# A change to a kernel

A Trainium2 kernel in raw Bass. Each change is traced through the code before it is run; then its result is given, and at the end why.

## The inputs

From the reference program:

~~~python
D_MODEL = 1024
BATCH = 1
SEQ = 1024
DEPTH = 1
DEC_BATCH = 1
DEC_SEQ = 64
PAST_LEN = 256
CHUNK = 64
MIX_WIDTH = D_MODEL
RWKV_WIDTH = MIX_WIDTH // 2
RWKV_HEAD = 64
RWKV_HEADS = RWKV_WIDTH // RWKV_HEAD
DECAY_LORA = 32
AAA_LORA = 32
GATE_LORA = 64
GLA_WIDTH = MIX_WIDTH - RWKV_WIDTH
GLA_HEADS = 4
GLA_DV = GLA_WIDTH // GLA_HEADS
GLA_DK = GLA_DV // 2
GLA_KEY_WIDTH = GLA_HEADS * GLA_DK
GLA_GATE_RANK = 16
GLA_TAU = 16.0
RWKV_PROJ = 3 * RWKV_WIDTH + DECAY_LORA + AAA_LORA + GATE_LORA
GLA_PROJ = 2 * GLA_KEY_WIDTH + GLA_WIDTH + GLA_GATE_RANK + GLA_WIDTH
IN_PROJ = RWKV_PROJ + GLA_PROJ
N_GROUPS = 4
EXPERTS_PER_GROUP = 4
N_EXPERTS = N_GROUPS * EXPERTS_PER_GROUP
TOP_K = 2
D_EXPERT = 512
RMS_EPS = 1e-6
LNX_EPS = 64e-5
kernel_name = "rwkv7_gla_hier_moe_streaming_step"
~~~

The reference program's inputs, by name, type and shape:

~~~text
x_prompt: float32 [1, 1024, 1024]
x_sample: float32 [1, 64, 1024]
c_prompt: float32 [1, 1024]
c_sample: float32 [1, 1024]
state_rwkv_shift: float32 [1, 1, 1664]
state_rwkv_wkv: float32 [1, 1, 8, 64, 64]
state_gla_kv: float32 [1, 1, 4, 64, 128]
w_ada: float32 [1, 1024, 6144]
b_ada: float32 [1, 6144]
norm1_g: float32 [1, 1024]
norm2_g: float32 [1, 1024]
w_in: float32 [1, 1024, 3216]
mu_shift: float32 [1, 1664]
w0: float32 [1, 512]
w_decay_up: float32 [1, 32, 512]
a0: float32 [1, 512]
w_a_up: float32 [1, 32, 512]
w_g_up: float32 [1, 64, 512]
k_k: float32 [1, 512]
k_a: float32 [1, 512]
r_k: float32 [1, 8, 64]
lnx_w: float32 [1, 512]
lnx_b: float32 [1, 512]
w_gla_gate_up: float32 [1, 16, 256]
b_gla_gate: float32 [1, 256]
gla_norm_g: float32 [1, 512]
w_out: float32 [1, 1024, 1024]
w_router_group: float32 [1, 1024, 4]
b_router_group: float32 [1, 4]
w_router_expert: float32 [1, 1024, 16]
b_router_expert: float32 [1, 16]
w_expert_gate: float32 [1, 16, 1024, 512]
w_expert_up: float32 [1, 16, 1024, 512]
w_expert_down: float32 [1, 16, 512, 1024]
w_ada_final: float32 [1024, 2048]
b_ada_final: float32 [2048]
normf_g: float32 [1024]
~~~

## The kernel

This version passes the check below. Parts that the changes do not touch are left out, as marked.

~~~python
from contextlib import ExitStack
import concourse.bass as bass
from concourse import mybir
F32 = mybir.dt.float32
I32 = mybir.dt.int32
U32 = mybir.dt.uint32
ALU = mybir.AluOpType
ACT = mybir.ActivationFunctionType
AX_X = mybir.AxisListType.X
P = 128
D = 1024
KT = D // P
# ... lines 13 to 18 left out
NJ = RW // P
# ... lines 20 to 23 left out
DE = 512
# ... lines 25 to 41 left out
NBO = max((2 * T - sum(S_MAIN + tail_of(p) for p in range(k)) + k * (S_OVER - 1)) // S_OVER for k in range(2, NE + 1))
NBO += -NBO % 8
NPASS = NBO // 2
NTILE = T_OVER + NPASS
RMS_EPS, LNX_EPS = 1e-6, 64e-5
DECAY_SCALE = -0.6065306597126334
F_A, F_B, F_K, F_R, F_V, F_WG, F_BG = [NJ * i for i in range(7)]
# ... lines 49 to 54 stand in the diff
for _name, _n in (("mu", 13), ("w0", 4), ("a0", 4), ("kk", 4), ("ka", 4), ("rk", 4), ("lw", 4), ("lb", 4),
                  ("bg", 2), ("gn", 4), ("n1", 8), ("sh", 13)):
    PC[_name] = _rows
    _rows += _n
NPAR = _rows
def build(nc, a, o, debug=None):
    ctx = ExitStack()
    with ctx:
# ... lines 63 to 68 left out
        d = {
            "scores": dram("block_scores", (2, 16, 4 * DIAG)),
            "inverse": dram("block_inverse", (2, 64, 256)),
            "mod": dram("mod_rows", (2, 8 * D)),
            "feat": dram("feature_major", (F_TILES * P, T)),
            "x1": dram("x_after_mixer", (T, D)),
            "h2": dram("moe_input", (T, D)),
            "y": dram("expert_rows", (NTILE * P, D)),
        }
        banks = ctx.enter_context(nc.psum_tensor("banks", [P, 8 * 512], F32))
        psum = [banks[:, 512 * i:512 * i + 512] for i in range(8)]
        c = {
            "ident": sb("ident", [P, P]), "ones": sb("ones", [P, P]), "headones": sb("headones", [P, P]),
            "after": sb("after", [P, P]),
# ... lines 83 to 87 left out
            "cT": sb("cT", [P, KT, 32]),
# ... lines 89 to 103 left out
        with nc.sbuf_tensor("feats0", [P, F_TILES, P], F32) as feats0:
# ... lines 105 to 110 left out
        with nc.sbuf_tensor("final_rows", [P, 2, 3, D], F32) as final_rows:
# ... lines 112 to 120 left out
def substitution(pool, U, N, V, part, strict, ident, m, then, last):
    G_ = pool
    then(G_.tensor_tensor(N[0:m], U[0:m], strict[0:m], ALU.mult))
    then(G_.tensor_tensor(V[0:m], N[0:m], ident[0:m], ALU.add))
    for r in range(14, 0, -1):
        shape = [m, r, 15 - r]
        to = part[0:m, 0:r * (15 - r)].rearrange("p (s t) -> p s t", s=r)
        rows = V[0:m, 0:r, r + 1:16]
        then(G_.tensor_tensor(to, N[0:m, 0:r, r:r + 1].to_broadcast(shape), V[0:m, r:r + 1, r + 1:16].to_broadcast(shape), ALU.mult))
        add = G_.tensor_tensor(rows, rows, to, ALU.add)
# ... lines 131 to 133 left out
def keep_running(pe, bank, ident, count):
    for _ in range(count):
        pe.matmul(bank[:, 0:P], ident[:, :], ident[:, :], start=True, stop=True)
def over4(mask):
    return mask.unsqueeze(1).to_broadcast([mask.shape[0], 4, mask.shape[1]])
def need(eng, sem, value):
    if not isinstance(value, int) or value > 0:
        eng.wait_ge(sem, value)
def reg(eng, value):
    return value if isinstance(value, int) else eng.to_reg(value)
def modulation_block(nc, a, d, c, psum):
    with nc.cleanup_on_exit(), ExitStack() as ctx:
# ... lines 146 to 152 left out
        cs = sb("cs", [2, D])
        ce = sb("ce", [2, D])
        cT = c["cT"]
        prow = sb("prow", [P, P])
        xin = sb("xin", [P, NT, D])
        sq = sb("sq", [P, D])
# ... lines 159 to 182 left out
        mod_done = sem("mod_done")
# ... lines 184 to 218 left out
        def _(pool):
            nc.gpsimd.memset(cT[:, :, :], 0.0).then_inc(cT_zeroed, 1)
# ... lines 221 to 230 left out
            nc.gpsimd.affine_select(out=c["ident"][:, :], in_=c["ones"][:, :], pattern=[[1, P]], compare_op=ALU.is_equal,
# ... lines 232 to 243 left out
            for g in range(2):
                for q in range(4):
                    pool.dma_start(brow[32 * q:32 * q + 32, g, :], a["b_ada"][:, 1024 * g + 256 * q:1024 * g + 256 * q + 256].to_broadcast([32, 256])).then_inc(b_loaded, 16)
# ... lines 247 to 254 left out
        def _(pe):
            pe.wait_ge(ident_made, 1)
            pe.wait_ge(c_step, 4)
            for k in range(KT):
                mm = pe.transpose(psum[6][:, 2 * k:2 * k + 2], cs[:, k * P:(k + 1) * P], c["ident"][0:2, 0:2])
            mm.then_inc(c_turned, 1)
            pe.wait_ge(cT_ready, 1)
            def x_tile(n):
                m = rows_of(n)
                pe.wait_ge(xn_ready, n + 1)
                for h in range(2):
                    need(pe, x_read[h], n - 1)
                    for q in range(4):
                        mm = pe.transpose(x_b[n % 2][h][:, q * P:q * P + m], xin[0:m, n, (4 * h + q) * P:(4 * h + q + 1) * P],
                                          c["ident"][0:m, 0:m])
                    mm.then_inc(x_turned[h], 1)
            def mod_group(g):
                for q in range(KT):
                    if q % 4 == 0:
                        pe.wait_ge(w_loaded[g][q // 4], 16)
                    for r in range(4):
                        mm = pe.matmul(mod_b[g][32 * r:32 * r + 32, 0:256], cT[:, q, :], W[:, g, q, 256 * r:256 * r + 256],
                                       start=q == 0, stop=q == KT - 1)
                mm.then_inc(mod_done, 1)
            def turn_row(g):
                pe.wait_ge(row_ready, g + 1)
                for h in range(2):
                    mm = pe.transpose(row_b[g][:, P * h:P * h + P], modrow[:, g, P * h:P * h + P], c["ident"][:, :])
# ... lines 283 to 286 left out
            pe.transpose(psum[7][:, 0:NPAR], prow[0:NPAR, :], c["ident"][0:NPAR, 0:NPAR]).then_inc(p_turned, 1)
# ... lines 288 to 293 left out
        def _(act):
# ... lines 295 to 302 left out
            def rstd_of(n):
# ... lines 304 to 308 left out
                nc.scalar.activation(rstd[0:m, n:n + 1], ss[0:m, n:n + 1], ACT.Ln, scale=1.0 / D, bias=eps[0:m, :]).then_inc(log_ready, 1)
# ... lines 310 to 327 left out
        def _(dve):
# ... lines 329 to 332 left out
            nc.vector.tensor_copy(cT[:, :, 0:2], psum[6][:, 0:2 * KT].rearrange("p (k b) -> p k b", b=2)).then_inc(cT_ready, 1)
# ... lines 334 to 355 left out
            for half in range(2):
                q = slice(64 * half, 64 * half + 64)
                nc.vector.tensor_copy(c["ident64"][q, :], c["ident"][q, q]).then_inc(mask_step, 1)
# ... lines 359 to 361 left out
            for half in range(2):
                q = slice(64 * half, 64 * half + 64)
                nc.vector.tensor_tensor(c["level"][q, :, :], c["level"][q, :, :], c["after"][q, q].unsqueeze(1).to_broadcast([64, 2, 64]), ALU.mult).then_inc(mask_step, 1)
            dve.wait_ge(mask_step, 13)
            dve.wait_ge(b_loaded, 128)
            for g in range(2):
                dve.wait_ge(mod_done, g + 1)
# ... lines 369 to 376 left out
def projection_block(nc, a, d, c, banks):
    with nc.cleanup_on_exit(), ExitStack() as ctx:
        sems = {}
        def sg(name):
            if name not in sems:
                sems[name] = nc.alloc_semaphore(name=name)
            return sems[name]
# ... lines 384 to 390 left out
        w_mod = c["feats0"][:, 0:32, :].rearrange("p (k r) n -> p k (r n)", k=KT)
        b_mod = sb("b_mod", [P, P])
        mod = sb("mod", [P, P])
# ... lines 394 to 416 left out
        w_fin = a["w_ada_final"].rearrange("(k p) n -> p k n", p=P)
        b_fin = a["b_ada_final"].rearrange("(l n) -> l n", l=1)
        feat = d["feat"]
        q0, k0, v0, r0 = RP, RP + GK, RP + 2 * GK, RP + 2 * GK + GV
        g0 = r0 + GR
        GLA = {"dg": ("k", 5, r0),
               "q0": ("r", 5, q0), "k0": ("v", 6, k0), "va0": ("k", 6, v0), "vb0": ("r", 6, v0 + P), "ga0": ("v", 7, g0), "gb0": ("k", 7, g0 + P),
               "va1": ("r", 7, v0 + 2 * P), "q1": ("v", 8, q0 + P), "k1": ("k", 8, k0 + P), "ga1": ("r", 8, g0 + 2 * P), "gb1": ("v", 9, g0 + 3 * P),
               "vb1": ("k", 9, v0 + 3 * P)}
        block = ctx.enter_context(nc.Block())
# ... lines 427 to 437 stand in the diff
        def of_row(buf, i, rows=slice(0, P), at=0):
            if i == 0:
                return buf[rows, at:at + 704].rearrange("p (c t) -> p c t", c=2)
            return buf[rows, at + 704:at + T]
        def tiles(ap):
            return ap[:, X1].rearrange("p (n t) -> p n t", t=P)
# ... lines 444 to 446 left out
        def _(sp):
            def w_load(n, at, m=P):
                sp.dma_start(W[n][:, :, 0:m], w_in[:, :, bass.ds(at, m)]).then_inc(sg("w_loaded_" + n), 16)
            def gla_load(name):
                slot, use, at = GLA[name]
                sp.wait_ge(sg(slot + "_done"), use - 1)
# ... lines 453 to 461 stand in the diff
                need(sp, sg("g_done"), j)
                for lo, hi, name in ((0, 32, "w_decay_up"), (32, 64, "w_a_up"), (64, 128, "w_g_up")):
                    sp.dma_start(up[lo:hi, :], a[name][0][:, bass.ds(j * P, P)]).then_inc(sg("up_loaded"), 16)
            sp.sem_inc(sg("w_loaded_v"), 16)
            w_load("k", RW)
            w_load("r", 0)
# ... lines 468 to 474 left out
            for j in range(NJ):
                mod_load(j, 0)
# ... lines 477 to 481 left out
                else:
                    gla_load("dg")
                    gla_load("q0")
                mod_load(j, 1)
                if j < NJ - 1:
                    sp.wait_ge(sg("v_done"), j + 2)
# ... lines 488 to 496 stand in the diff
                sp.wait_ge(sg("made_" + n), ready)
                sp.dma_start(feat[row * P:row * P + P, :], out[n][:, :]).then_inc(sg(f"last_{n}_stored"), 16)
# ... lines 499 to 505 stand in the diff
            fetch(0, F_QD)
            store("K", F_KI + 1, NJ + 2)
            store("W", F_SG + 2, NJ + 2)
            for n in "AR":
                sp.wait_ge(sg("stored_" + n), 16 * (NJ + 2))
            for n in "BK":
# ... lines 512 to 522 left out
        def _(pool):
# ... lines 524 to 542 left out
            pool.wait_ge(sg("masks16"), 4)
            nc.gpsimd.tensor_tensor(part16[:, 16:24], part16[:, 0:8], part16[:, 8:16], ALU.mult).then_inc(sg("masks16"), 1)
            pool.wait_ge(sg("masks16"), 5)
            nc.gpsimd.tensor_tensor(c["quarter"][:, :], part16[:, 16:20], part16[:, 20:24], ALU.add).then_inc(sg("masks16"), 1)
            pool.wait_ge(sg("masks16"), 6)
            def store(n, row, src, ready):
                need(pool, sg("made_" + n), ready)
# ... lines 550 to 561 stand in the diff
                mod_store(j, 0)
                mod_store(j, 1)
                need(pool, sg("v_mixed"), 2 * j + 2)
                pool.dma_start(feat[bass.ds((F_V + j) * P, P), :], mix["v"][:, :]).then_inc(sg("stored_V"), 16)
                for n, f in (("W", F_WG), ("G", F_BG), ("A", F_A), ("B", F_B), ("K", F_K), ("R", F_R)):
                    store(n, f + j, out[n], j + 1)
            for j in range(NJ):
                features(j)
            mod_store(NJ - 1, 2)
# ... lines 571 to 581 left out
            for u in range(2):
                pool.dma_start(d["inverse"][u], V16[64 * u:64 * u + 64, :, :].rearrange("p s t -> p (s t)")).then_inc(sg("first_V16_out"), 16)
            store("K", F_KI, out["K"], NJ + 1)
            store("A", F_GV, out["A"], NJ + 1)
            store("B", F_GV + 1, out["B"], NJ + 1)
            store("W", F_SG, out["W"], NJ + 1)
            store("A", F_GV + 2, out["A"], NJ + 2)
# ... lines 589 to 595 stand in the diff
            return banks[0:rows, 512 * (first + i):512 * (first + i) + hi - lo]
        @block.tensor
        def _(pe):
            def project(dst, w):
                for i, (lo, hi) in enumerate(CHUNKS):
                    for q in range(KT):
                        mm = pe.matmul(out_of(dst, i), w[:, q, :], hT[:, q, lo:hi], start=q == 0, stop=q == KT - 1)
                return mm
            def raise_rank(dst, lo_row, hi_row, src):
                for i, (lo, hi) in enumerate(CHUNKS):
                    mm = pe.matmul(out_of(dst, i), up[lo_row:hi_row, :], src[lo_row:hi_row, lo:hi], start=True, stop=True)
                return mm
            def head_sums(dst, src):
                for i, (lo, hi) in enumerate(CHUNKS):
                    mm = pe.matmul(out_of(dst, i), c["headones"][:, :], src[:, lo:hi], start=True, stop=True)
                return mm
# ... lines 612 to 619 stand in the diff
                                       start=q == 0, stop=q == KT - 1)
                if ks[-1] == KT - 1:
                    mm.then_inc(sg("ada_done"), 1)
            def raise_two(src):
                for i, (lo, hi) in enumerate(CHUNKS):
                    w_mm = pe.matmul(out_of(A, i), up[0:32, :], src[0:32, lo:hi], start=True, stop=True)
                    a_mm = pe.matmul(out_of(B, i), up[32:64, :], src[32:64, lo:hi], start=True, stop=True)
# ... lines 627 to 641 left out
                for u in range(2):
                    for v in range(1 + u):
                        at = slice(64 * v, 64 * v + 64) if u else slice(SEQ, T)
                        mm = pe.matmul(banks[64 * v:64 * v + 64, 7 * 512 + 64 * (2 * u + g):7 * 512 + 64 * (2 * u + g) + 64],
                                       out["B"][q, at], out["A"][q, at], start=True, stop=True)
                mm.then_inc(sg("diagonal_done"), 1)
            def features(j):
# ... lines 649 to 656 stand in the diff
                project(B, W["r"]).then_inc(sg("r_done"), 1)
                if j:
                    diagonal(j - 1, 0)
                mod_turn(j, 0, range(0, KT // 2))
                need(pe, sg("k_read"), 2 * j + 2)
                need(pe, sg("r_read"), 2 * j + 2)
                pe.wait_ge(sg("lora_made"), 3)
# ... lines 664 to 667 left out
                mod_turn(j, 0, range(KT // 2, KT))
# ... lines 669 to 674 left out
                mod_turn(j, 1)
# ... lines 676 to 703 left out
            mod_turn(NJ - 1, 2)
# ... lines 705 to 840 left out
        def _(dve):
# ... lines 842 to 857 left out
            def centre(i):
# ... lines 859 to 862 left out
                need(dve, sg("mid_taken"), 2 * i + 2)
                nc.vector.tensor_tensor(tiles(b), tiles(b), mid[:, 0:NP].unsqueeze(2).to_broadcast([P, NP, P]), ALU.subtract).then_inc(sg("b_centred"), 1)
                nc.vector.tensor_scalar(b[:, X2], b[:, X2], mid[:, NP:NT], None, ALU.subtract).then_inc(sg("b_centred"), 1)
                need(dve, sg("b_centred"), 2 * i + 2)
            def ends(dst, i, at):
                need(dve, sg("ep_made"), i + 1)
                d2 = dst[:, at, :].rearrange("p a n -> p (a n)")
# ... lines 870 to 878 stand in the diff
            dve.wait_ge(sg("lora_made"), 3)
            def features(j):
                dve.wait_ge(sg("k_read"), 2 * j + 2)
                dve.wait_ge(sg("k_before"), j + 1)
                need(dve, sg("k_squared"), j)
# ... lines 884 to 891 stand in the diff
                dve.wait_ge(sg("w_read"), j + 1)
                nc.vector.tensor_scalar(sig_w[:, :], sig_w[:, :], DECAY_SCALE, None, ALU.mult).then_inc(sg("ld_made"), 1)
                dve.wait_ge(sg("ld_made"), j + 1)
                need(dve, sg("em_made"), j)
                nc.vector.tensor_tensor_scan(b[:, :], reset[:, :], sig_w[:, :], 0.0, ALU.mult, ALU.add).then_inc(sg("b_summed"), 1)
                mod_add(j, 0)
                centre(j)
# ... lines 899 to 911 left out
                mod_add(j, 1)
# ... lines 913 to 979 left out
            mod_add(NJ - 1, 2)
# ... lines 981 to 984 left out
def recurrence_block(nc, a, o, d, c, psum):
    with nc.cleanup_on_exit(), ExitStack() as ctx:
        sems = {}
        def sg(name):
            if name not in sems:
                sems[name] = nc.alloc_semaphore(name=name)
            return sems[name]
        def sb(name, shape, dt=F32):
            return ctx.enter_context(nc.sbuf_tensor("mixer_" + name, shape, dt))
        ident, ones, headones = c["ident"], c["ones"], c["headones"]
# ... lines 995 to 1013 left out
        w_out = sb("w_out", [P, KT, D])
        wr = sb("wr", [P, KT, NG + NE])
        rbias = sb("rbias", [P, NG + NE])
        rows = sb("rows", [P, 3, D])
        rows_s = sb("rows_s", [P, 3, 512])
        HALF = ((slice(0, DEC), slice(0, 512)), (slice(DEC, P), slice(512, D)))
        x, x1, h2 = [sb(n, [P, D]) for n in ("x", "x1", "h2")]
# ... lines 1021 to 1056 left out
        def feats_of(n):
            return (f"feats{n % 2}_loaded", 32 * ((n + 1) // 2) + 16 * (1 - n % 2))
        def gates_of(n):
            return (f"gates{n % 2}_loaded", 32 * ((n + 1) // 2))
        @block.sync
        def _(sp):
# ... lines 1063 to 1074 left out
            def load_feats(n):
# ... lines 1076 to 1078 left out
                for lo, hi in ((0, 20), (28, 36)):
                    sp.dma_start(feats[u][:, lo:hi, :], feat[:, lo:hi, cols]).then_inc(sg(f"feats{u}_loaded"), 16)
            def load_gates(n):
# ... lines 1082 to 1084 left out
                for lo, hi in ((20, 28), (36, 40)):
                    sp.dma_start(feats[u][:, lo:hi, :], feat[:, lo:hi, cols]).then_inc(sg(f"gates{u}_loaded"), 16)
# ... lines 1087 to 1090 left out
            def store_inverse(n):
                w(sp, "V16_made", n - 1)
                w(sp, f"blocks{n % 2}_loaded", 16 * (n // 2))
                sp.dma_start(d["inverse"][n % 2], V16[:, :, :].rearrange("p s t -> p (s t)")).then_inc(sg("V16_out"), 16)
            def load_blocks(n, m):
# ... lines 1096 to 1098 left out
                sp.dma_start(blocks[0:m, n % 2], of_tile[0:m]).then_inc(sg(f"blocks{n % 2}_loaded"), 16)
# ... lines 1100 to 1110 left out
            def row(i, at):
                sp.dma_start(rows[:, i, :], d["mod"][0:1, at * D:(at + 1) * D].to_broadcast([P, D])).then_inc(sg("rows_loaded"), 16)
                for q, cols in HALF:
                    sp.dma_start(rows_s[q, i, :], d["mod"][1:2, at * D + cols.start:at * D + cols.stop].to_broadcast([DEC, 512])).then_inc(sg("rows_loaded"), 16)
# ... lines 1115 to 1117 left out
            def second_loads():
# ... lines 1119 to 1122 left out
                sp.dma_start(rbias[:, 0:NG], a["b_router_group"].to_broadcast([P, NG])).then_inc(sg("router_loaded"), 16)
                sp.dma_start(rbias[:, NG:], a["b_router_expert"].to_broadcast([P, NE])).then_inc(sg("router_loaded"), 16)
                part_of_w_out(0)
                part_of_w_out(1)
            def third_loads():
                part_of_w_out(2)
                part_of_w_out(3)
                sp.dma_start(h2[:, :], a["norm2_g"].to_broadcast([P, D])).then_inc(sg("rows_loaded"), 16)
                for q, cols in HALF:
                    sp.dma_start(x1[q, 0:512], a["norm2_g"][:, cols].to_broadcast([DEC, 512])).then_inc(sg("rows_loaded"), 16)
# ... lines 1133 to 1177 left out
        def _(pe):
            def turn(bank, src, m, n1, name):
                for j in range(src.shape[1]):
                    mm = pe.transpose(bank[0:m, j * P:(j + 1) * P], src[:, j, 0:m], ident[:, :])
# ... lines 1182 to 1200 left out
            def back(n0, n):
# ... lines 1202 to 1233 left out
                def ht(half):
                    def run():
# ... lines 1236 to 1243 left out
                        for q in range(4):
                            mm = pe.transpose(b_[:, q * P:(q + 1) * P], h2[:, (4 * half + q) * P:(4 * half + q + 1) * P], ident[:, :])
# ... lines 1246 to 1270 left out
                def ht_sample():
                    w(pe, "ATT1_read", n + 1)
                    w(pe, "h2_made", n0)
                    for q in range(4):
                        mm = pe.transpose(psum[7][:, q * P:q * P + P], h2[:, q * P:q * P + P], ident[:, :])
# ... lines 1276 to 1482 left out
            def turn_state(i):
                pe.wait_ge(sg("S_made"), (1, NT)[i])
                pe.wait_ge(sg("SA_read"), (1, NT)[i])
                for j in range(NJ):
                    mm = pe.transpose(psum[6][0:64, j * P:(j + 1) * P], S[:, j, :], ident[:, :])
                mm.then_inc(sg("S_turned"), 1)
            def turn_first_state():
                pe.wait_ge(sg("state_loaded"), 48)
                pe.wait_ge(sg("TGV_read"), 1)
                for j in range(NJ):
                    mm = pe.transpose(psum[7][:, j * 64:(j + 1) * 64], state_in[0:64, j * P:(j + 1) * P], ident[0:64, 0:64])
# ... lines 1494 to 1533 left out
        def _(act):
# ... lines 1535 to 1542 left out
            def back(n0, m):
# ... lines 1544 to 1552 left out
                def norm():
# ... lines 1554 to 1557 left out
                    rsqrt(st[0:m, 1:2], st[0:m, 0:1], 1.0 / D, 1, m, "x1_log", "x1_rstd", n0)
# ... lines 1559 to 1561 left out
                def norm_sample():
# ... lines 1563 to 1565 left out
                    rsqrt(st[:, 1:2], psum[4][:, 0:1], 1.0 / D, 1, P, "x1_log", "x1_rstd", n0)
# ... lines 1567 to 1680 left out
        def _(dve):
# ... lines 1682 to 1752 left out
            def front(n, u, m, n0, n1, n2, m_next):
# ... lines 1754 to 1756 left out
                def scaled_states():
# ... lines 1758 to 1760 left out
                    for v in range(2):
# ... lines 1762 to 1764 left out
                        else:
                            nc.vector.tensor_tensor(Ss[q, :, q], S[q, :, :], c["decay_mid"][q, :, at].to_broadcast([64, NJ, 64]), ALU.mult).then_inc(sg("Ss_made"), 1)
                    w(dve, "O_done", n0)
                    w(dve, "G_made", n0)
                    for v in range(2):
# ... lines 1770 to 1772 left out
                        else:
                            nc.vector.tensor_tensor(Gs[q, v::2, :], G[q, :, :], c["gla_mid"][q, :, at].to_broadcast([64, 2, P]), ALU.mult).then_inc(sg("Gs_made"), 1)
# ... lines 1775 to 1780 left out
                def spread(n, m):
                    w(dve, f"blocks{n % 2}_loaded", 16 * (n // 2 + 1))
# ... lines 1783 to 1785 left out
                    V.tensor_tensor(base, blocks[0:m, n % 2].unsqueeze(2).to_broadcast([m, 8, 4, 16]),
                                    c["quarter"][0:m, :].unsqueeze(1).unsqueeze(3).to_broadcast([m, 8, 4, 16]), ALU.mult).then_inc(sg("TX_made"), 1)
# ... lines 1788 to 1803 left out
                def attention():
                    for g in range(2):
                        w(dve, f"ATT{g}_done", n1)
                        w(dve, "O_done", n0)
                        V.tensor_tensor(ATT[0:m, :].rearrange("p (j g b) -> p g j b", j=2, g=2)[:, g, :, 0:m],
                                        psum[6 + g][0:m, 0:256].rearrange("p (j b) -> p j b", j=2)[:, :, 0:m],
                                        c["upto"][0:m, 0:m].unsqueeze(1).to_broadcast([m, 2, m]), ALU.mult).then_inc(sg(f"ATT{g}_read"), 1)
# ... lines 1811 to 1851 left out
                nc.vector.tensor_tensor(G[:, :, :], G[:, :, :], c["gla_end"][:, :, at].to_broadcast([P, 2, P]), ALU.mult).then_inc(sg("G_made"), 1)
# ... lines 1853 to 1863 left out
                nc.vector.tensor_tensor(S[:, :, :], S[:, :, :], c["decay_end"][:, :, at].to_broadcast([P, NJ, 64]), ALU.mult).then_inc(sg("S_made"), 1)
# ... lines 1865 to 1879 left out
def experts_block(nc, a, d, c, psum, final_rows):
    with nc.cleanup_on_exit(), ExitStack() as ctx:
        sems = {}
        def sg(name):
            if name not in sems:
                sems[name] = nc.alloc_semaphore(name="moe_" + name)
            return sems[name]
        def sb(name, shape, dt=F32):
            return ctx.enter_context(nc.sbuf_tensor("moe_" + name, shape, dt))
        ident, ones, after, logits, share = c["ident"], c["ones"], c["after"], c["logits"], c["share"]
# ... lines 1890 to 1902 left out
        either, sum1, sum2 = [sb(n, [P, PAD + NT, NE]) for n in ("either", "sum1", "sum2")]
# ... lines 1904 to 1920 left out
        be, slot_f = sb("be", [P, NBO]), sb("slot_f", [P, NT, 2])
# ... lines 1922 to 1925 left out
        wg, wu = [sb(n, [P, 2, KT, DE]) for n in ("wg", "wu")]
        wd = sb("wd", [P, 2, DE // P, D])
        xg, xgo = sb("xg", [P, 2, D]), sb("xgo", [P, D])
        idx = sb("idx", [P, 1], I32)
        xT = sb("xT", [P, 2, KT, S_MAX])
        xTt, xTo = sb("xTt", [P, KT, P]), sb("xTo", [P, KT, P])
        at_pos = xT[:, :, :, :].rearrange("p u k s -> p (u k s)")[:, 0:2 * NT * P].rearrange("p (n i c) -> p n i c", n=NT, i=2)
        sil, hid = [sb(n, [P, DE // P, S_MAX]) for n in ("sil", "hid")]
        found = sil[:, :, :].rearrange("p a s -> p (a s)")[:, 0:2 * NE * NE].rearrange("p (i e n) -> p i e n", i=2, e=NE)
# ... lines 1935 to 1940 stand in the diff
        TILES = []
        for p_ in range(NE):
            if tail_of(p_) and TAIL_AT[p_] % P == 0:
                TILES.append(("tail", TAIL_AT[p_] // P))
            TILES.append(("main", p_))
        def tail_tile(g):
            return TILES.index(("tail", g))
# ... lines 1948 to 1969 left out
        def _(sp):
            def load(e, u, before):
                w(sp, "gate_done", before)
                sp.dma_start(wg[:, u], gate[:, bass.ds(e, 1)].rearrange("p e k n -> p (e k) n")).then_inc(sg(f"gate{u}_loaded"), 16)
                w(sp, "up_done", before)
                sp.dma_start(wu[:, u], up[:, bass.ds(e, 1)].rearrange("p e k n -> p (e k) n")).then_inc(sg(f"up{u}_loaded"), 16)
                w(sp, "down_done", before)
                sp.dma_start(wd[:, u], down[:, bass.ds(e, 1)].rearrange("p e k n -> p (e k) n")).then_inc(sg(f"down{u}_loaded"), 16)
            def tail_out(p):
                if tail_of(p) == 0:
                    return
                sp.wait_ge(sg("ytail_read"), p + 1)
                n, by = tail_of(p), wide(p)
                cols = 8 * by
                row = T_TAIL * P + TAIL_AT[p]
# ... lines 1985 to 1997 stand in the diff
                        sp.dma_start(d["y"][T_TAIL * P + lo:T_TAIL * P + hi, :], xTo[0:hi - lo, :, :].rearrange("p k n -> p (k n)")).then_inc(sg("y_zeroed"), 16)
                    for r in range(2):
                        for i, at in enumerate((5, 7, 6)):
                            sp.dma_start(final_rows[:, r, i, :], d["mod"][r:r + 1, at * D:(at + 1) * D].to_broadcast([P, D])).then_inc(sg("rows_loaded"), 16)
                    sp.dma_start(xgo[:, :], a["normf_g"].rearrange("(l n) -> l n", l=1).to_broadcast([P, D])).then_inc(sg("rows_loaded"), 16)
                load(sp.value_load(order[0:1, p:p + 1], min_val=0, max_val=NE - 1), p % 2, p - 1)
# ... lines 2004 to 2013 left out
        def _(pool):
# ... lines 2015 to 2030 left out
            def take(i):
# ... lines 2032 to 2034 left out
                pool.indirect_dma_start(out=xg[:, i % 2, :], out_offset=None, in_=d["h2"],
                                        in_offset=bass.IndirectOffsetOnAxis(ap=plan_token[:, col:col + 1], axis=0)).then_inc(sg(f"x{i % 2}_loaded"), 16)
# ... lines 2037 to 2063 left out
        @block.tensor
        def _(pe):
            def flat(v, lo):
                return v[:, lo:lo + NT, :].rearrange("p n e -> p (n e)")
            pe.wait_ge(sg("pads_made"), 3)
            pe.wait_ge(sg("either_made"), 1)
            pe.matmul(psum[0][:, 0:NT * NE], after[:, :], flat(either, PAD), start=True, stop=False)
# ... lines 2071 to 2076 stand in the diff
                for i in range(2):
                    mm = pe.matmul(psum[2][:, 0:NTILE], at_pos[:, n, i, :], at_tile[:, n, i, :],
                                   start=n == 0 and i == 0, stop=n == NT - 1 and i == 1)
            mm.then_inc(sg("plan_done"), 1)
            def turn(xt, h):
                for q in range(4):
                    mm = pe.transpose(psum[3 + h][:, q * P:(q + 1) * P], xt[:, (4 * h + q) * P:(4 * h + q + 1) * P], ident[:, :])
                mm.then_inc(sg(f"turned{h}"), 1)
            def turn_tile(i, tails):
                pe.wait_ge(sg(f"x{i % 2}_loaded"), 16 * (i // 2 + 1))
# ... lines 2087 to 2098 left out
            def gate_up(p):
# ... lines 2100 to 2103 left out
                pe.wait_ge(sg(f"gate{u}_loaded"), loaded)
                w(pe, "sil_made", 2 * p - 1)
                product(p, wg, psum[0], 0).then_inc(sg("gate_half"), 1)
                pe.wait_ge(sg(f"up{u}_loaded"), loaded)
                w(pe, "hid_made", 2 * p - 1)
                product(p, wu, psum[1], 0).then_inc(sg("up_half"), 1)
                if new_tail(p) is not None:
                    turn_tile(tail_tile(new_tail(p)), p)
                w(pe, "sil_made", 2 * p)
                product(p, wg, psum[2], 2).then_inc(sg("gate_done"), 1)
                w(pe, "hid_made", 2 * p)
                product(p, wu, psum[7], 2).then_inc(sg("up_done"), 1)
# ... lines 2116 to 2121 stand in the diff
                        pe.wait_ge(sg("hid_made"), 2 * p + 1 + q // 2)
                        mm = pe.matmul(psum[5 + h][:, :], hid[:, q, 0:S_MAIN], wd[:, u, q, 512 * h:512 * h + 512], start=q == 0, stop=q == DE // P - 1)
                    if h == 0 or n:
                        mm.then_inc(sg("rows_done"), 1)
                if n:
                    pe.wait_ge(sg("turn0_read"), main_tile(min(p + 1, NE - 1)) + 1)
                    for q in range(DE // P):
                        for g in range(P // by):
                            mm = pe.matmul(psum[3][by * g:by * g + n, 0:8 * by], hid[:, q, S_MAIN:S_MAIN + n], wd[:, u, q, 8 * by * g:8 * by * (g + 1)],
                                           start=q == 0, stop=q == DE // P - 1)
                mm.then_inc(sg("down_done"), 1)
            def over_pass(k):
# ... lines 2134 to 2144 left out
                for u in range(2):
                    for h in range(2):
                        w(pe, f"turn{h}_read", now)
                    for name, wt, bank, done, read, reado in (("gate", wg, psum[2 * u], "gate_done", "sil_made", "silo_made"),
                                                              ("up", wu, psum[1 + 6 * u], "up_done", "hid_made", "hido_made")):
                        pe.wait_ge(sg(read), 2 * NE - 1 + u)
                        w(pe, reado, at[u])
                        w(pe, f"{name}{u}_loaded", loaded)
# ... lines 2153 to 2157 left out
                for u in range(2):
                    w(pe, "hido_made", at[u + 2])
                    w(pe, "hoT_made", at[u + 1])
                    for q in range(2):
                        mm = pe.transpose(psum[4][:, q * P:(q + 1) * P], hido[:, u, q * P:(q + 1) * P], ident[:, :])
                    mm.then_inc(sg("hido_turned"), 1)
                    w(pe, "hoT_made", at[u + 2])
                    w(pe, f"down{u}_loaded", loaded)
                    pe.wait_ge(sg("y_read"), 2 * NE - 1 + u)
                    w(pe, "yo_read", at[u])
                    for q in range(DE // P):
                        for g in range(2):
                            mm = pe.matmul(psum[5 + u][64 * g:64 * g + 64, :], hoT[:, u, q % 2, 64 * (q // 2):64 * (q // 2) + 64],
# ... lines 2171 to 2177 stand in the diff
                gate_up(p)
                if p + 1 < NE:
                    turn_tile(main_tile(p + 1), min(p, len(TAILED)))
                down_rows(p)
            pe.sem_inc(sg("hido_turned"), 2)
            passes(pe, over_pass)
        @block.scalar
        def _(act):
# ... lines 2186 to 2227 left out
            def over_pass(k):
# ... lines 2229 to 2234 left out
                for u in range(2):
                    w(act, "gate_done", act.to_reg(2 * k + NE + u + 1))
                    w(act, "hido_made", at[u])
                    nc.scalar.activation(silo[:, u, :], psum[2 * u][:, 0:256], ACT.Silu).then_inc(sg("silo_made"), 1)
                for u in range(2):
                    w(act, "down_done", act.to_reg(2 * k + NE + u + 1))
                    nc.scalar.copy(yo[:, u, :], psum[5 + u][:, :]).then_inc(sg("yo_read"), 1)
                    w(act, "yo_read", at[u + 2])
                    for g in range(2):
                        act.dma_start(d["y"][bass.ds(2 * S_OVER * k + T_OVER * P + S_OVER * u, S_OVER), 512 * g:512 * g + 512],
                                      yo[64 * g:64 * g + 64, u, :]).then_inc(sg("yo_stored"), 16)
                w(act, "yo_stored", act.to_reg(64 * k + 64))
# ... lines 2247 to 2252 stand in the diff
            act.sem_inc(sg("yo_read"), 2)
            passes(act, over_pass)
            for u in range(2):
                act.wait_ge(sg(f"y{u}_stored"), 16 * NE // 2)
            act.wait_ge(sg("tails_out"), 1)
            act.wait_ge(sg("y_zeroed"), 16 * (NPASS + len(GAPS)))
            act.sem_inc(sg("all_stored"), 1)
        @block.vector
        def _(dve):
# ... lines 2262 to 2266 left out
            def wide(v, shape):
                return v.unsqueeze(2).to_broadcast(shape)
# ... lines 2269 to 2271 left out
            def by_group(v):
                return v.unsqueeze(3).to_broadcast(E16)
            def by_member(v):
                return v.unsqueeze(2).to_broadcast(E16)
            def places(v):
                then(V.tensor_tensor(ahead[:, :, :, :], v.unsqueeze(2).to_broadcast(E44), v.unsqueeze(3).to_broadcast(E44), ALU.subtract))
                then(V.tensor_tensor(beats[:, :, :, :], ahead[:, :, :, :], earlier[:, :, :].unsqueeze(1).to_broadcast(E44), ALU.is_gt))
# ... lines 2279 to 2298 left out
            def each(v):
                return v[:, :].unsqueeze(1).to_broadcast(ALL)
# ... lines 2301 to 2306 left out
            then(V.tensor_tensor(loads, total.unsqueeze(1).to_broadcast(ALL2), total.unsqueeze(2).to_broadcast(ALL2), ALU.subtract))
            then(V.tensor_tensor(loads, loads, earlier16[:, :, :], ALU.is_gt))
            then(reduce(place[:, :], loads, ALU.add))
            then(V.tensor_tensor(loads, place[:, :].unsqueeze(2).to_broadcast(ALL2), count[:, 0:NE].unsqueeze(1).to_broadcast(ALL2), ALU.is_equal))
            then(V.tensor_tensor(found[0:1, 0, :, :], loads[0:1].rearrange("p e n -> p n e"), count[0:1, 0:NE].unsqueeze(1).to_broadcast([1, NE, NE]), ALU.mult))
            then(reduce(order_f[0:1, :], found[0:1, 0, :, :], ALU.add))
            V.tensor_copy(order[0:1, :], order_f[0:1, :]).then_inc(sg("order_made"), 1)
            then(V.tensor_tensor(found[:, :, :, :], loads.unsqueeze(1).to_broadcast([P, 2, NE, NE]), c["by_place"][:, :, :].unsqueeze(2).to_broadcast([P, 2, NE, NE]), ALU.mult))
# ... lines 2315 to 2334 left out
            then(V.tensor_tensor(taken[:, :, :, :], slot[:, :, :].unsqueeze(2).to_broadcast([P, NT, 2, NE]), chosen[:, :, :, :], ALU.mult))
# ... lines 2336 to 2342 left out
            then(V.tensor_tensor(by_choice, count_i[:, 0:NTILE].unsqueeze(1).to_broadcast([P, 2 * NT, NTILE]),
                                 choices(tile_i[:, :, :]).to_broadcast([P, 2 * NT, NTILE]), ALU.is_equal))
            dve.wait_ge(sg("token_made"), 2)
            V.tensor_tensor(at_tile[:, :, :, :].rearrange("p n i b -> p n (i b)"), at_tile[:, :, :, :].rearrange("p n i b -> p n (i b)"),
                            token[:, :].unsqueeze(2).to_broadcast([P, NT, 2 * NTILE]), ALU.mult).then_inc(sg("tiles_hot"), 1)
            for n in range(0, NT, 3):
                V.tensor_tensor(at_pos[:, n:n + 3, :, :].rearrange("p n i c -> p (n i) c"), count_i[:, :].unsqueeze(1).to_broadcast([P, 6, P]),
                                choices(pos_i[:, n:n + 3, :]).to_broadcast([P, 6, P]), ALU.is_equal).then_inc(sg("pos_hot"), 1)
# ... lines 2351 to 2371 left out
            then(V.tensor_tensor(ended[:, :, :], end[:, :].unsqueeze(1).to_broadcast([P, NBO, NE]),
                                 count[:, 0:NBO].unsqueeze(2).to_broadcast([P, NBO, NE]), ALU.is_le))
# ... lines 2374 to 2401 left out
            def over_pass(k):
# ... lines 2403 to 2408 left out
                for u in range(2):
                    w(dve, "up_done", dve.to_reg(2 * k + NE + u + 1))
                    w(dve, "silo_made", at[u + 2])
                    w(dve, "hido_turned", at[u])
                    V.tensor_tensor(hido[:, u, :], silo[:, u, :], psum[1 + 6 * u][:, 0:256], ALU.mult).then_inc(sg("hido_made"), 1)
                for u in range(2):
                    w(dve, "hido_turned", at[u + 2])
                    w(dve, "down_done", dve.to_reg(2 * k + NE + u - 1))
# ... lines 2417 to 2422 stand in the diff
                    dve.wait_ge(sg("rows_loaded"), 112)
                    for r in range(2):
                        V.scalar_tensor_tensor(final_rows[:, r, 1, :], final_rows[:, r, 1, :], 1.0, xgo[:, :], ALU.add, ALU.mult).then_inc(sg("rows_made"), 1)
            dve.sem_inc(sg("hido_made"), 2)
            dve.sem_inc(sg("hoT_made"), 2)
            passes(dve, over_pass)
def combine_block(nc, a, o, d, c, rows, banks):
    with nc.cleanup_on_exit(), ExitStack() as ctx:
        sems = {}
        def sg(name):
            if name not in sems:
                sems[name] = nc.alloc_semaphore(name="final_" + name)
            return sems[name]
        def sb(name, shape, dt=F32):
            return ctx.enter_context(nc.sbuf_tensor("final_" + name, shape, dt))
        y1, y2, x = [sb(n, [P, NT, D]) for n in ("y1", "y2", "x")]
# ... lines 2439 to 2442 left out
        slots, share, ident = c["slots"], c["share"], c["ident"]
# ... lines 2444 to 2454 left out
        def _(sp):
            for n, m in TILES:
                sp.wait_ge(sg(f"y{max(n - 2, 0)}_loaded"), 32)
                sp.dma_start(x[0:m, n, :], d["x1"][n * P:n * P + m, :]).then_inc(sg(f"x{n}_loaded"), 16)
# ... lines 2459 to 2472 left out
        def _(pool):
            nc.gpsimd.memset(eps[:, :], RMS_EPS).then_inc(sg("eps_made"), 1)
            for n, m in TILES:
                for i, y in enumerate((y1, y2)):
                    pool.indirect_dma_start(out=y[0:m, n, :], out_offset=None, in_=d["y"],
                                            in_offset=bass.IndirectOffsetOnAxis(ap=slots[0:m, n, i:i + 1], axis=0)).then_inc(sg(f"y{n}_loaded"), 16)
# ... lines 2479 to 2483 left out
        def _(pe):
            for r in range(2):
                mm = pe.transpose(banks[0:13, 7 * 512 + r * P:7 * 512 + (r + 1) * P], c["shifts"][:, :, r], ident[:, :])
            mm.then_inc(sg("shifts_turned"), 1)
            for n, m in TILES:
                pe.wait_ge(sg("diag_made"), 2 * n + 2)
                pe.wait_ge(sg(f"y{n}_loaded"), 32)
# ... lines 2491 to 2499 left out
        def _(act):
# ... lines 2501 to 2503 left out
            for n, m in TILES:
                for i in range(2):
                    nc.scalar.activation(diag[:, n, i, :], ident[:, :], ACT.Copy, scale=share[:, n, i:i + 1]).then_inc(sg("diag_made"), 1)
            act.wait_ge(sg("eps_made"), 1)
            for n, m in TILES:
# ... lines 2509 to 2511 left out
                nc.scalar.activation(st[0:m, n, 1:2], st[0:m, n, 0:1], ACT.Ln, scale=1.0 / D, bias=eps[0:m, :]).then_inc(sg("log_made"), 1)
# ... lines 2513 to 2515 left out
        def _(dve):
            V = nc.vector
            def head(n, m):
# ... lines 2519 to 2521 left out
                dve.wait_ge(sg(f"x{n}_loaded"), 16)
# ... lines 2523 to 2537 left out
INPUTS = ["x_prompt", "x_sample", "c_prompt", "c_sample", "state_rwkv_shift", "state_rwkv_wkv", "state_gla_kv",
# ... lines 2539 to 2541 left out
          "w_expert_gate", "w_expert_up", "w_expert_down", "w_ada_final", "b_ada_final", "normf_g"]
OUTPUTS = [(1, SEQ, D), (1, DEC, D), (1, 1, RP), (1, 1, 8, 64, 64), (1, 1, 4, 64, 128),
# ... lines 2544 to 2557 left out
~~~

## The check

Each version is built for the chip and then run in the instruction-level simulator with its race detector on. The run must end, and the outputs must be finite and agree with the reference within bounds. A version can fail by a data race, a semaphore race, a deadlock, NaN or inf, wrong values, a read of memory that it has not written, or a refusal by the build. The simulator fills memory that was never written with NaN and refuses most reads of bytes that still belong to an earlier tile.

## Change 1, to the kernel above

~~~diff
--- before.py
+++ after.py
@@ -49,6 +49,7 @@
 F_QD, F_KI, F_GV, F_SG = 28, 30, 32, 36
 F_TILES = 40
 W_FIRST = F_TILES - 8
+LAST_FINAL = 3
 F_EARLY = F_GV + 3
 PC = {}
 _rows = 0
@@ -427,11 +428,14 @@
         def gla_done(eng, name):
             slot, use, _ = GLA[name]
             eng.wait_ge(sg(slot + "_done"), use)
+        def piece(j, u):
+            return 2 * j + u
+        PIECES = 2 * NJ + 1
         def mod_piece(j, u):
             if u < 2:
                 at = 2 * D + D * j + 512 * u
                 return w_ada, a["b_ada"], at, at
-            return w_fin, b_fin, 512 * j, 6 * D + 512 * j
+            return w_fin, b_fin, 512 * LAST_FINAL, 6 * D + 512 * LAST_FINAL
         def of_bank(first, i, rows=P):
             three = banks[0:rows, 512 * first:512 * first + 1536].rearrange("p (c t) -> p c t", c=3)
             return three[:, 0:2, 0:352] if i == 0 else three[:, 2, 0:T - 704]
@@ -453,9 +457,9 @@
                 w_load(slot, at, GR if name == "dg" else P)
             def mod_load(j, u):
                 w_, b_, at, _ = mod_piece(j, u)
-                need(sp, sg("ada_done"), 3 * j + u)
+                need(sp, sg("ada_done"), piece(j, u))
                 sp.dma_start(w_mod[:, :, :], w_[:, :, bass.ds(at, 512)]).then_inc(sg("ada_loaded"), 16)
-                need(sp, sg("ada_added"), 3 * j + u)
+                need(sp, sg("ada_added"), piece(j, u))
                 for r in range(4):
                     sp.dma_start(b_mod[32 * r:32 * r + 32, :], b_[:, bass.ds(at + P * r, P)].to_broadcast([32, P])).then_inc(sg("ada_loaded"), 16)
             def up_load(j):
@@ -488,9 +492,10 @@
                     w_load("v", 2 * RW + (j + 1) * P)
                 else:
                     gla_load("k0")
-                mod_load(j, 2)
                 if j < NJ - 1:
                     up_load(j + 1)
+                else:
+                    mod_load(j, 2)
             for name in ("va0", "vb0", "ga0", "gb0", "va1", "q1", "k1", "ga1", "gb1", "vb1"):
                 gla_load(name)
             def store(n, row, ready):
@@ -499,7 +504,7 @@
             def fetch(lo, hi):
                 sample = feat.rearrange("(f p) t -> p f t", p=P)[:, lo:hi, SEQ:T]
                 sp.dma_start(c["feats0"][:, lo:hi, 0:DEC], sample).then_inc(sg("first_fetched"), 16)
-            sp.wait_ge(sg("ada_done"), 3 * NJ)
+            sp.wait_ge(sg("ada_done"), PIECES)
             for n in "ABKRWG":
                 sp.wait_ge(sg("stored_" + n), 16 * NJ)
             sp.wait_ge(sg("stored_V"), 16 * NJ)
@@ -550,12 +555,10 @@
                 pool.dma_start(feat[bass.ds(row * P, P), :], src[:, :]).then_inc(sg("stored_" + n), 16)
             def mod_store(j, u):
                 *_, at = mod_piece(j, u)
-                need(pool, sg("ada_added"), 3 * j + u + 1)
+                need(pool, sg("ada_added"), piece(j, u) + 1)
                 for r in range(4):
                     pool.dma_start(d["mod"][:, bass.ds(at + P * r, P)], mod[32 * r:32 * r + 2, :]).then_inc(sg("ada_stored"), 16)
             def features(j):
-                if j:
-                    mod_store(j - 1, 2)
                 if j == NJ - 1:
                     pool.wait_ge(sg("k_done"), NJ)
                     nc.gpsimd.memset(W["k"][:, :, GR:32], 0.0).then_inc(sg("dg_zeroed"), 1)
@@ -589,7 +592,7 @@
             store("G", F_SG + 1, out["G"], NJ + 1)
             store("R", F_QD + 1, out["R"], NJ + 2)
             pool.wait_ge(sg("stored_V"), 16 * NJ)
-            pool.wait_ge(sg("ada_stored"), 64 * 3 * NJ)
+            pool.wait_ge(sg("ada_stored"), 64 * PIECES)
             pool.wait_ge(sg("first_V16_out"), 32)
         def out_of(first, i, rows=P):
             lo, hi = CHUNKS[i]
@@ -612,8 +615,8 @@
             def mod_turn(j, u, ks=range(KT)):
                 if ks[0] == 0:
                     pe.wait_ge(sg("lora_made"), 3)
-                    need(pe, sg("ada_loaded"), 240 * j + 80 * (u + 1))
-                    need(pe, sg("ada_added"), 3 * j + u)
+                    need(pe, sg("ada_loaded"), 80 * (piece(j, u) + 1))
+                    need(pe, sg("ada_added"), piece(j, u))
                 for q in ks:
                     for r in range(4):
                         mm = pe.matmul(mod_bank[32 * r:32 * r + 32, :], c["cT"][:, q, :], w_mod[:, q, P * r:P * r + P],
@@ -649,8 +652,6 @@
                 need(pe, sg("w_loaded_k"), 16 * (j + 1))
                 need(pe, sg("g_read"), j)
                 project(A, W["k"]).then_inc(sg("k_done"), 1)
-                if j:
-                    mod_turn(j - 1, 2)
                 need(pe, sg("w_loaded_r"), 16 * (j + 1))
                 need(pe, sg("lora_read"), 2)
                 need(pe, sg("bonus_used"), j)
@@ -870,9 +871,9 @@
                 nc.vector.tensor_copy(d2[:, 0:NP], tiles(ep)[:, :, P - 1]).then_inc(sg("end_made"), 1)
                 nc.vector.tensor_copy(d2[:, NP:NT], ep[:, T - 1:T]).then_inc(sg("end_made"), 1)
             def mod_add(j, u):
-                need(dve, sg("ada_done"), 3 * j + u + 1)
-                need(dve, sg("ada_loaded"), 240 * j + 80 * (u + 1))
-                need(dve, sg("ada_stored"), 64 * (3 * j + u))
+                need(dve, sg("ada_done"), piece(j, u) + 1)
+                need(dve, sg("ada_loaded"), 80 * (piece(j, u) + 1))
+                need(dve, sg("ada_stored"), 64 * piece(j, u))
                 nc.vector.tensor_tensor(mod[:, :], mod_bank, b_mod[:, :], ALU.add).then_inc(sg("ada_added"), 1)
             dve.wait_ge(sg("lora_read"), 3)
             token_mix("v", kk, par[:, PC["mu"] + 12:PC["mu"] + 13], "lora_mixed", slice(12, 13), 0)
@@ -884,8 +885,6 @@
                 token_mix("k", mix["k"], col("mu", j + 4), "k_mixed", bass.ds(4 + j, 1), 3 * j + 1)
                 dve.wait_ge(sg("k_mixed"), 2 * j + 2)
                 nc.vector.tensor_scalar(kk[:, :], mix["k"][:, :], col("kk", j), None, ALU.mult).then_inc(sg("kk_made"), 1)
-                if j:
-                    mod_add(j - 1, 2)
                 dve.wait_ge(sg("r_read"), 2 * j + 2)
                 dve.wait_ge(sg("r_before"), j + 1)
                 token_mix("r", mix["r"], col("mu", j), "r_mixed", bass.ds(j, 1), 3 * j + 2)
@@ -1935,6 +1934,11 @@
         silo, hido = [sb(n, [P, 2, 256]) for n in ("silo", "hido")]
         hoT = sb("hoT", [P, 2, 2, P])
         yrow, ytail, yo = sb("yrow", [P, 2, D]), sb("ytail", [P, 2, 512]), sb("yo", [P, 2, 512])
+        w_mod = [wg[:, 1], wu[:, 1], wd[:, 1].rearrange("p k (h n) -> p (k h) n", h=2)]
+        b_mod = silo[:, :, :].rearrange("p u n -> p (u n)")[:, 0:P * LAST_FINAL]
+        mod = hido[:, :, :].rearrange("p u n -> p (u n)")[:, 0:P * LAST_FINAL]
+        w_fin = a["w_ada_final"].rearrange("(k p) n -> p k n", p=P)
+        b_fin = a["b_ada_final"].rearrange("(l i r n) -> r l i n", l=1, r=4, n=P)
         gate = a["w_expert_gate"].rearrange("l e (k p) n -> p (l e) k n", p=P)
         up = a["w_expert_up"].rearrange("l e (k p) n -> p (l e) k n", p=P)
         down = a["w_expert_down"].rearrange("l e (k p) n -> p (l e) k n", p=P)
@@ -1985,13 +1989,19 @@
                 for g in range(P // by):
                     sp.dma_start(d["y"][row:row + n, cols * g:cols * (g + 1)],
                                  ytail[by * g:by * g + n, p % 2, 0:cols]).then_inc(sg(f"ytail{p % 2}_stored"), 16)
+            for i in range(LAST_FINAL):
+                sp.dma_start(w_mod[i], w_fin[:, :, 512 * i:512 * i + 512]).then_inc(sg(f"mod{i}_loaded"), 16)
+            for r in range(4):
+                sp.dma_start(b_mod[32 * r:32 * r + 32, :].rearrange("p (i n) -> p i n", n=P), b_fin[r][:, 0:LAST_FINAL, :].to_broadcast([32, LAST_FINAL, P])).then_inc(sg("mod_bias_loaded"), 16)
             sp.wait_ge(sg("order_made"), 1)
             for p in range(NE):
                 if p == 1:
+                    sp.wait_ge(sg("mod_done"), LAST_FINAL)
                     for u in range(2):
                         sp.wait_ge(sg(f"x{u}_loaded"), 16)
                 if p == 5:
                     sp.wait_ge(sg("zero_made"), 1)
+                    sp.wait_ge(sg("mod_stored"), 64)
                     for i in range(NPASS):
                         sp.dma_start(d["y"][(T_OVER + i) * P:(T_OVER + i + 1) * P, :], xTo[:, :, :].rearrange("p k n -> p (k n)")).then_inc(sg("y_zeroed"), 16)
                     for lo, hi in GAPS:
@@ -2071,6 +2081,14 @@
             pe.wait_ge(sg("summed"), 1)
             pe.matmul(psum[1][:, 0:NE], ones[:, :], sum2[:, PAD + NP, :], start=True, stop=True).then_inc(sg("counted"), 1)
             pe.matmul(psum[0][:, 0:NT * NE], ones[:, :], flat(sum2, PAD - 1), start=False, stop=True).then_inc(sg("ranked"), 1)
+            for i in range(LAST_FINAL):
+                pe.wait_ge(sg(f"mod{i}_loaded"), 16)
+                for q in range(KT):
+                    for r in range(4):
+                        mm = pe.matmul(psum[6][32 * r:32 * r + 32, P * i:P * i + P], c["cT"][:, q, :], w_mod[i][:, q, P * r:P * r + P],
+                                       start=q == 0, stop=q == KT - 1)
+                mm.then_inc(sg("mod_done"), 1)
+            keep_running(pe, psum[5], ident, 12)
             pe.wait_ge(sg("tiles_hot"), 1)
             for n in range(NT):
                 pe.wait_ge(sg("pos_hot"), n // 3 + 1)
@@ -2116,6 +2134,8 @@
             def down_rows(p):
                 u, n, by = p % 2, tail_of(p), wide(p)
                 pe.wait_ge(sg(f"down{u}_loaded"), 16 * (p // 2 + 1))
+                if p == 0:
+                    pe.wait_ge(sg("mod_added"), 1)
                 for h in range(2):
                     w(pe, "y_read", 2 * p - 1 + h)
                     for q in range(DE // P):
@@ -2171,7 +2191,7 @@
                                            wd[:, u, q, 512 * g:512 * g + 512], start=q == 0, stop=q == DE // P - 1)
                     mm.then_inc(sg("down_done"), 1)
             pe.wait_ge(sg("plan_made"), 1)
-            keep_running(pe, psum[6], ident, 11)
+            keep_running(pe, psum[5], ident, 11)
             turn_tile(0, 0)
             turn_tile(1, 0)
             for p in range(NE):
@@ -2247,6 +2267,10 @@
                 act.sem_inc(sg("pass_stored"), 1)
             put_tail(0)
             put_main(0)
+            act.wait_ge(sg("mod_added"), 1)
+            for r in range(4):
+                act.dma_start(d["mod"][:, 6 * D:6 * D + 512 * LAST_FINAL].rearrange("b (i n) -> b i n", n=512)[:, :, P * r:P * r + P],
+                              mod[32 * r:32 * r + 2, :].rearrange("p (i n) -> p i n", n=P)).then_inc(sg("mod_stored"), 16)
             for p in range(NE):
                 expert(p)
             act.sem_inc(sg("silo_made"), 2)
@@ -2417,6 +2441,9 @@
                     V.tensor_copy(hoT[:, u, :, :], psum[4][:, 0:256].rearrange("p (a b) -> p a b", a=2)).then_inc(sg("hoT_made"), 1)
             put_tail(0)
             put_main(0)
+            dve.wait_ge(sg("mod_done"), LAST_FINAL)
+            dve.wait_ge(sg("mod_bias_loaded"), 64)
+            V.tensor_tensor(mod, psum[6][:, 0:P * LAST_FINAL], b_mod, ALU.add).then_inc(sg("mod_added"), 1)
             for p in range(NE):
                 expert(p)
                 if p == 6:
~~~

### Trace

1. The hunks in order.
- `LAST_FINAL = 3`: a constant.
- `piece(j, u)` = 2j+u and `PIECES` = 9. `mod_piece(., 2)` now names only columns 1536..2047 of `w_fin`, stored at 6D+1536.
- SP projection: `mod_load` thresholds change. `mod_load(j, 2)` runs only for j = 3. The tail wait becomes `PIECES`.
- Pool: `mod_store(j-1, 2)` is removed from `features`, and the final wait is 64*9.
- PE and DVE: `mod_turn(j-1, 2)` and `mod_add(j-1, 2)` are removed from `features`, and thresholds change.
- Experts buffers: `w_mod` is laid over `wg/wu/wd[:, 1]`, `b_mod` over `silo`, `mod` over `hido`.
- SP experts: three weight loads, four bias loads, a `mod_done` wait at p = 1 and a `mod_stored` wait at p = 5.
- PE experts: 96 matmuls into `psum[6]`, `keep_running` on `psum[5]`, and a `mod_added` wait in `down_rows(0)`.
- Act: four stores to `d["mod"]`. DVE: one add out of `psum[6]`.

2. Projection numbering. SP issues pieces 0,1 (j=0), 2,3, 4,5, then 6,7 and `mod_load(3, 2)` = piece 8. The order is consecutive. PE runs `mod_turn(j,0)`, `mod_turn(j,1)`, then `mod_turn(NJ - 1, 2)`; DVE and Pool follow the same order. Each load increments `ada_loaded` by 16 + 4*16 = 80, so piece p is complete at 80*(p+1): 80 first, 400 for piece 4, 720 last. Stores add 64 each, and `ada_stored` is 64*p before the add of piece p, ending at 576 = 64*9. The counts agree.

3. Can a later load fill the count of an earlier one? Piece p+1's weight load waits `ada_done` >= p+1. PE reaches that value only after waiting for all 80*(p+1), so nothing of piece p is outstanding. Its bias load waits `ada_added` >= p+1, so `b_mod` has been read. `mod` is rewritten only after `ada_stored` 64*p, which covers every earlier store. The one-buffer discipline holds.

4. What went with the removed blocks? Each contained waits on `ada_*` and, on PE, `lora_made`. PE still waits `pe.wait_ge(sg("lora_made"), 3)` in `features`. DVE still waits `r_read` 2j+2 before mixing r. Pool's `mod_store(j,0)` waits `ada_added` 2j+1. SP's `up_load(j + 1)` carries its own `need(sp, sg("g_done"), j)`. Some neighbouring lines of those engines are left out, so an order resting on the removed waits cannot be excluded entirely, but none is visible among the printed ones.

5. Cycle in projection? SP in trip j+1 waits for `ada_added` 2j+2, which is `mod_add(j,1)`. That needs `mod_turn(j,1)` and the store of piece 2j, issued by Pool in `features(j)` ahead of its other stores. Formerly the third load of trip j waited for that same add, at 3j+2. For j = 3 piece 8 sits after `gla_load("k0")`, its former place. No new backward edge arises.

6. Coverage of `d["mod"]`. Experts cover 6D+512*i for i = 0,1,2 and projection covers 6D+1536..2047. Together that is 6D..8D, once each. The printed reader of rows 6 and 7 is the `final_rows` load at p = 5, behind `sp.wait_ge(sg("mod_stored"), 64)`; four stores of 16 give 64, so the threshold means all landed.

7. Shapes in experts. `wg[:, 1]` is [128, 8, 512]. `wd[:, 1]` is [128, 4, 1024], and splitting 1024 as (2, 512) and merging gives [128, 8, 512] with uniform step 512. Used only as a scratch layout, it matches `w_fin[:, :, 512*i:...]` = [128, 8, 512]. The bias view: 2048 = i 4 * r 4 * n 128, offset 512i+128r+n; `b_fin[r][:, 0:3, :]` is [1,3,128], broadcast to [32,3,128], and the destination is 384 columns as [32,3,128]. The store is [2,3,128] on both sides. 384 fits in `silo`'s 512 columns.

8. Values. Row 32r+b, column 128i+n receives `cT[:, q, b]` against weight column 512i+128r+n. The store with the same r puts it at 6D+512i+128r+n. Bias is laid out identically. `cT` columns 2..31 were zeroed in the first block, so all 128 rows are finite. `cT` is printed in `c`, allocated in `build`. Agreement holds.

9. PSUM flags on `psum[6]`. The four r groups are open together but each has its own 32-partition quadrant; the Trainium skill's PSUM page makes such groups independent. For i = 1, `start` clears the bits of the bank in that quadrant but not data, and group i = 0 is finished there. No sum is lost.

10. Does anything overwrite `psum[6]` before the add? After the matmuls PE runs `keep_running(pe, psum[5], ident, 12)`, the plan in `psum[2]`, `keep_running` on `psum[5]` again (moved off 6), turns in 3 and 4, gate/up in 0,1,2,7. The next writer of 6 is `down_rows(0)` at h = 1, after `pe.wait_ge(sg("mod_added"), 1)`. So DVE's read is alone in the bank. `psum[5]` has no printed reader before `down_rows(0)`, whose first matmul starts afresh.

11. Reuse of the weight slots. At p = 0 `load` fills u = 0 only. At p = 1 SP first waits `mod_done` 3, incremented on the last matmul of each piece, so the reads are over before `wg[:, 1]`, `wu[:, 1]` and `wd[:, 1]` are overwritten. PE waits each `mod{i}_loaded` 16, a single DMA per semaphore.

12. Reuse of `silo` and `hido`. Act writes `silo` only in `over_pass`, after `gate_done` beyond NE, which follows PE's `mod_added` wait; the bias read is over. DVE writes `hido` there after `up_done` beyond NE; that needs expert 5's weights, loaded by SP after `mod_stored` 64, so the stores have finished reading. Aliases inside the left-out routing lines are not shown; `silo` and `hido` are declared after `found`, and no printed routing line names them.

13. Deadlock in experts? SP issues the seven loads before `order_made`, so the loads that PE's mod matmuls wait for need nothing from routing. DVE needs `mod_done` and the bias after `put_main(0)`; those puts need turns issued before `gate_up(0)`. Act waits `mod_added` before `expert(0)`; DVE supplies it without expert work. What PE needs from Act in `gate_up(0)` is `turn0_read`, which comes from the puts ahead of Act's `mod_added` wait; PE's own `mod_added` wait comes later, in `down_rows(0)`. SP at p = 1 waits `mod_done`, independent of p = 1's weights. At p = 5 `mod_stored` depends on Act before `expert(0)`. The chain closes forward.

14. Legality. The DVE add takes one PSUM input and one SBUF input into SBUF, FP32, all starting at partition 0. Act issues plain DMAs from SBUF to DRAM. The outputs at partitions 32r follow the column-tile rule. Seven more semaphores are added; the total cannot be formed from the printed lines. No SBUF is added.

15. Weighing. No fault was met. The riskiest new access is DVE's read of `psum[6]` against PE's later down product, closed by the `mod_added` wait at p = 0; next is the overwrite of the u = 1 weights, closed by `sp.wait_ge(sg("mod_done"), LAST_FINAL)`. Remaining doubt rests on left-out lines. The forecast is that the version will pass.

Verdict before the run: it passes the check (chance of passing: 87 in 100).

### Result

The version passed the check. It also gave the right result on a Trainium2 chip.

## Why change 1 passed

A near version failed with a semaphore race:

~~~text
SemaphoreRace: PE (I-9720) waits for semaphore $100 moe_mod_loaded >= 16, which can be met by SP (I-8875) (incremented it to 16) and also by SP (I-8877) (incremented it to 48): on hardware the wait may pass after either.
~~~

From that version to this one:

~~~diff
--- before.py
+++ after.py
@@ -1991,5 +1991,5 @@
                                  ytail[by * g:by * g + n, p % 2, 0:cols]).then_inc(sg(f"ytail{p % 2}_stored"), 16)
             for i in range(LAST_FINAL):
-                sp.dma_start(w_mod[i], w_fin[:, :, 512 * i:512 * i + 512]).then_inc(sg("mod_loaded"), 16)
+                sp.dma_start(w_mod[i], w_fin[:, :, 512 * i:512 * i + 512]).then_inc(sg(f"mod{i}_loaded"), 16)
             for r in range(4):
                 sp.dma_start(b_mod[32 * r:32 * r + 32, :].rearrange("p (i n) -> p i n", n=P), b_fin[r][:, 0:LAST_FINAL, :].to_broadcast([32, LAST_FINAL, P])).then_inc(sg("mod_bias_loaded"), 16)
@@ -2083,5 +2083,5 @@
             pe.matmul(psum[0][:, 0:NT * NE], ones[:, :], flat(sum2, PAD - 1), start=False, stop=True).then_inc(sg("ranked"), 1)
             for i in range(LAST_FINAL):
-                pe.wait_ge(sg("mod_loaded"), 16 * (i + 1))
+                pe.wait_ge(sg(f"mod{i}_loaded"), 16)
                 for q in range(KT):
                     for r in range(4):
~~~

The easiest place to break was PE's wait on the three weight loads that SP issues back to back with nothing between them. Here each load increments its own semaphore, `sg(f"mod{i}_loaded")`, and PE waits `pe.wait_ge(sg(f"mod{i}_loaded"), 16)`, so 16 can only mean that load i landed.

The near version put all three on `mod_loaded` and waited `16 * (i + 1)`. Its message says that PE's wait for `>= 16` can be met by SP I-8875, and also by SP I-8877, which brought the count to 48. The one wait there with threshold 16 is i = 0, so it could pass on another load while `w_mod[0]` was not complete. I-8875 and I-8877 are likely the first and third load.

The rule comes from the message and the DMA skill page: two DMAs in flight must not share a semaphore on which a wait counts one and not the other, unless the uncounted increment is ordered after the wait or after the increments that the wait counts. `mod_bias_loaded` is shared by four loads, but DVE waits for the full 64, which only all four can supply. No chip run of the near version is shown; this one gave the right result on a chip.

The other risks are closed by `mod_done` before the u = 1 slots are refilled, `mod_added` before `psum[6]` is rewritten, and `mod_stored` at 64 before the rows are read.

The trace in hindsight. The forecast was right. Step 11 decided it: "a single DMA per semaphore" is exactly the property that the near version lacked, though step 15 ranked other accesses as riskier and did not name this one. Recounted, nine pieces give 720 for `ada_loaded` and 576 for `ada_stored`, the matmuls into `psum[6]` number 96, and the new semaphores number seven. Step 4's doubt about neighbours left out, step 12's about aliases in the routing lines and step 14's unformed semaphore total all rested on lines not printed. The pass shows that nothing there broke this version under the check.

To carry over. When a change issues several DMA loads back to back and a consumer waits for them one by one, check that each load has its own semaphore; a shared one is sound for a wait on the full total, or where each increment that the wait does not count is ordered after the wait or after the increments that it counts.
